# Placement of the modulation (ada) work in the first and second FFN by a per-turn load model, plus wider spacing of the down-projection residuals

A Trainium2 kernel in Tile, reviewed for correctness before it was run.

## The reference

~~~python
import jax, jax.numpy as jnp
from jax import lax
import numpy as np
D_MODEL = 2048
BATCH = 1
SEQ = 256
DEPTH = 1
N_SUB = 3
D_FF = 5632
POOL_WINDOWS = (2, 4, 8, 16)
POOL_GROUPS = len(POOL_WINDOWS)
POOL_GROUP_W = D_MODEL // 8
POOL_W = POOL_GROUPS * POOL_GROUP_W
HEAD_DIM = 64
N_HEADS = 16
N_KV_HEADS = 2
GQA_GROUP = N_HEADS // N_KV_HEADS
WINDOW = 128
BLK = 128
NUM_BUCKETS = 32
MAX_EXACT = NUM_BUCKETS // 2
REL_MAX_DIST = 128
EPS = 1e-6
NEG_INF = -1e30
IN_SPLITS = (POOL_W, N_HEADS * HEAD_DIM, N_KV_HEADS * HEAD_DIM, N_KV_HEADS * HEAD_DIM, D_MODEL, D_MODEL)
IN_W = sum(IN_SPLITS)
kernel_name = "hybrid_pool_swa_gated_macaron_block"
def rms_norm(x, g):
    xf = x.astype(jnp.float32)
    y = xf * lax.rsqrt(jnp.mean(xf * xf, axis=-1, keepdims=True) + EPS)
    return (y * g.astype(jnp.float32)).astype(x.dtype)
def modulate(h, shift, scale):
    return h * (1 + scale) + shift
def swiglu(h, w_gu, w_down):
    g, u = jnp.split(h @ w_gu, 2, axis=-1)
    return (jax.nn.silu(g) * u) @ w_down
def multiscale_pool(u, pool_mix, pool_scale):
    B, S, _ = u.shape
    uf = u.astype(jnp.float32).reshape(B, S, POOL_GROUPS, POOL_GROUP_W)
    cs = jnp.pad(jnp.cumsum(uf, axis=1), ((0, 0), (1, 0), (0, 0), (0, 0)))
    t1 = np.arange(1, S + 1)
    outs = []
    for gi, w in enumerate(POOL_WINDOWS):
        lo = np.maximum(t1 - w, 0)
        cnt = np.minimum(t1, w).astype(np.float32)[None, :, None]
        win_sum = cs[:, 1:, gi] - cs[:, lo, gi]
        outs.append(win_sum / cnt - uf[:, :, gi])
    pooled = jnp.stack(outs, axis=2).astype(u.dtype)
    mixed = jnp.einsum('bsgc,gcd->bsgd', pooled, pool_mix)
    return mixed.reshape(B, S, POOL_W) * pool_scale
def rel_bucket_band():
    ql = np.arange(BLK)[:, None]
    j = np.arange(2 * BLK)[None, :]
    n = np.clip(BLK + ql - j, 0, None)
    nf = np.maximum(n, 1).astype(np.float32)
    large = MAX_EXACT + (np.log(nf / MAX_EXACT) / np.log(REL_MAX_DIST / MAX_EXACT)
                         * (NUM_BUCKETS - MAX_EXACT)).astype(np.int32)
    large = np.minimum(large, NUM_BUCKETS - 1)
    return np.where(n < MAX_EXACT, n, large).astype(np.int32)
def band_mask(nb):
    qpos = (np.arange(nb)[:, None, None] * BLK + np.arange(BLK)[None, :, None])
    kpos = ((np.arange(nb)[:, None, None] - 1) * BLK + np.arange(2 * BLK)[None, None, :])
    dist = qpos - kpos
    return (dist >= 0) & (dist < WINDOW) & (kpos >= 0)
def swa_sink_attention(q, k, v, q_gain, k_gain, sinks, rel_bias):
    B, S = q.shape[:2]
    nb = S // BLK
    q = rms_norm(q, q_gain)
    k = rms_norm(k, k_gain)
    qb = q.reshape(B, nb, BLK, N_KV_HEADS, GQA_GROUP, HEAD_DIM)
    def band(t):
        tb = t.reshape(B, nb, BLK, N_KV_HEADS, HEAD_DIM)
        prev = jnp.pad(tb, ((0, 0), (1, 0), (0, 0), (0, 0), (0, 0)))[:, :nb]
        return jnp.concatenate([prev, tb], axis=2)
    kband, vband = band(k), band(v)
    logits = jnp.einsum('bnqkgd,bnjkd->bnkgqj', qb, kband).astype(jnp.float32) * (HEAD_DIM ** -0.5)
    bias = rel_bias.astype(jnp.float32)[rel_bucket_band()]
    bias = jnp.transpose(bias, (2, 0, 1)).reshape(N_KV_HEADS, GQA_GROUP, BLK, 2 * BLK)
    logits = logits + bias
    mask = band_mask(nb)[None, :, None, None]
    logits = jnp.where(mask, logits, NEG_INF)
    sink = jnp.broadcast_to(sinks.astype(jnp.float32).reshape(1, 1, N_KV_HEADS, GQA_GROUP, 1, 1),
                            logits.shape[:-1] + (1,))
    p = jax.nn.softmax(jnp.concatenate([logits, sink], axis=-1), axis=-1)[..., :-1]
    out = jnp.einsum('bnkgqj,bnjkd->bnqkgd', p.astype(v.dtype), vband)
    return out.reshape(B, S, N_HEADS * HEAD_DIM)
def setup_inputs(seed: int = 0) -> dict:
    key = jax.random.key(seed)
    ks = jax.random.split(key, 24)
    L = DEPTH
    def dense(k, shape, fan_in):
        return jax.random.normal(k, shape, jnp.float32) * (fan_in ** -0.5)
    def gain(k, shape, s=0.05):
        return 1.0 + s * jax.random.normal(k, shape, jnp.float32)
    return {
        "x": jax.random.normal(ks[0], (BATCH, SEQ, D_MODEL), jnp.float32),
        "c": jax.random.normal(ks[1], (BATCH, D_MODEL), jnp.float32),
        "w_ada": dense(ks[2], (L, D_MODEL, 3 * N_SUB * D_MODEL), D_MODEL),
        "b_ada": 0.02 * jax.random.normal(ks[3], (L, 3 * N_SUB * D_MODEL), jnp.float32),
        "g_ffn1": gain(ks[4], (L, D_MODEL)),
        "w_ffn1_gu": dense(ks[5], (L, D_MODEL, 2 * D_FF), D_MODEL),
        "w_ffn1_down": dense(ks[6], (L, D_FF, D_MODEL), D_FF),
        "g_mix": gain(ks[7], (L, D_MODEL)),
        "w_in": dense(ks[8], (L, D_MODEL, IN_W), D_MODEL),
        "pool_mix": dense(ks[9], (L, POOL_GROUPS, POOL_GROUP_W, POOL_GROUP_W), POOL_GROUP_W),
        "pool_scale": gain(ks[10], (L, POOL_W), 0.1),
        "w_pool_up": dense(ks[11], (L, POOL_W, D_MODEL), POOL_W),
        "q_gain": gain(ks[12], (L, HEAD_DIM)),
        "k_gain": gain(ks[13], (L, HEAD_DIM)),
        "sinks": jax.random.normal(ks[14], (L, N_HEADS), jnp.float32),
        "rel_bias": 0.5 * jax.random.normal(ks[15], (NUM_BUCKETS, N_HEADS), jnp.float32),
        "w_attn_up": dense(ks[16], (L, N_HEADS * HEAD_DIM, D_MODEL), N_HEADS * HEAD_DIM),
        "w_o": dense(ks[17], (L, D_MODEL, D_MODEL), D_MODEL),
        "g_ffn2": gain(ks[18], (L, D_MODEL)),
        "w_ffn2_gu": dense(ks[19], (L, D_MODEL, 2 * D_FF), D_MODEL),
        "w_ffn2_down": dense(ks[20], (L, D_FF, D_MODEL), D_FF),
    }
def reference(x, c, w_ada, b_ada, g_ffn1, w_ffn1_gu, w_ffn1_down, g_mix, w_in, pool_mix,
              pool_scale, w_pool_up, q_gain, k_gain, sinks, rel_bias, w_attn_up, w_o,
              g_ffn2, w_ffn2_gu, w_ffn2_down):
    B, S, D = x.shape
    split_idx = [int(s) for s in np.cumsum(IN_SPLITS)[:-1]]
    for l in range(DEPTH):
        mod = (jax.nn.silu(c) @ w_ada[l] + b_ada[l]).reshape(B, 3 * N_SUB, 1, D)
        h = modulate(rms_norm(x, g_ffn1[l]), mod[:, 0], mod[:, 1])
        x = x + 0.5 * mod[:, 2] * swiglu(h, w_ffn1_gu[l], w_ffn1_down[l])
        h = modulate(rms_norm(x, g_mix[l]), mod[:, 3], mod[:, 4])
        z = h @ w_in[l]
        u_pool, q, k, v, ga, gb = jnp.split(z, split_idx, axis=-1)
        y_pool = multiscale_pool(u_pool, pool_mix[l], pool_scale[l]) @ w_pool_up[l]
        y_attn = swa_sink_attention(
            q.reshape(B, S, N_HEADS, HEAD_DIM),
            k.reshape(B, S, N_KV_HEADS, HEAD_DIM),
            v.reshape(B, S, N_KV_HEADS, HEAD_DIM),
            q_gain[l], k_gain[l], sinks[l], rel_bias) @ w_attn_up[l]
        merged = jax.nn.sigmoid(ga) * y_pool + jax.nn.sigmoid(gb) * y_attn
        x = x + mod[:, 5] * (merged @ w_o[l])
        h = modulate(rms_norm(x, g_ffn2[l]), mod[:, 6], mod[:, 7])
        x = x + 0.5 * mod[:, 8] * swiglu(h, w_ffn2_gu[l], w_ffn2_down[l])
    return x
_drawn_inputs = setup_inputs
def setup_inputs(seed=0):
    import zlib
    import numpy as np
    out = dict(_drawn_inputs(seed))
    spreads = {}
    factors = {'g_ffn1': 2.735,
     'g_mix': 3.112,
     'q_gain': 8.0,
     'k_gain': 8.0,
     'sinks': 21.376,
     'g_ffn2': 3.079}
    for name, (base, spread) in spreads.items():
        noise = np.random.default_rng([zlib.crc32(name.encode()), seed]).standard_normal(out[name].shape)
        drawn = base * np.exp(spread * noise) if base else spread * noise
        out[name] = __import__('jax').numpy.asarray(drawn.astype(out[name].dtype))
    for name, factor in factors.items():
        out[name] = (out[name] * factor).astype(out[name].dtype)
    return out
~~~

## The kernel before

This version passed the check below.

Parts that the change does not touch are left out, as marked.

~~~python
from collections import deque
from contextlib import ExitStack
import concourse.bass as bass
import concourse.tile as tile
from concourse import mybir
from concourse._compat import with_exitstack
from concourse.masks import make_identity
F32 = mybir.dt.float32
F32R = mybir.dt.float32r
BF16 = mybir.dt.bfloat16
AF = mybir.ActivationFunctionType
ALU = mybir.AluOpType
AX = mybir.AxisListType
P = 128
D = 2048
S = 256
T = S // P
DFF = 5632
KD = D // P
KF = DFF // P
NH, NKV, HD = 16, 2, 64
POOL_WINDOWS = (2, 4, 8, 16)
PW = 1024
GW = 256
EPS = 1e-6
NEG = -1e30
CW = 512
SW = 1024
NB = 32
TOE = 384
RAW = 6
T2 = 3
TAIL = 4
NS = 7
LAG = 2
@with_exitstack
def trunk_layer(ctx, tc, x, c, w_ada, b_ada, g_ffn1, w_ffn1_gu, w_ffn1_down, g_mix, w_in,
                pool_mix, pool_scale, w_pool_up, q_gain, k_gain, sinks, rel_bias, w_attn_up,
                w_o, g_ffn2, w_ffn2_gu, w_ffn2_down, pool_w, onehot, out):
    nc = tc.nc
    pool = lambda name, bufs=1, **kw: ctx.enter_context(tc.tile_pool(name=name, bufs=bufs, **kw))
    const = pool("const")
    sb = pool("sb")
    ps = pool("ps", space=bass.MemoryType.PSUM)
    dram = pool("dram", space=bass.MemoryType.DRAM)
    uid = [0]
    def nm(s):
        uid[0] += 1
        return f"{s}_{uid[0]}"
    def t_(shape, tag, bufs=1, dt=F32):
        return sb.tile(list(shape), dt, tag=tag, bufs=bufs, name=nm(tag))
    cur, rr, held = [0], [0], set()
    def bank_at(i, shape):
        return ps.tile(list(shape), F32, tag=f"bank{i}", name=nm("bank"))
    def bank(shape=(P, CW)):
        for _ in range(4):
            rr[0] = (rr[0] + 1) % 4
            i = (1 - cur[0]) * 4 + rr[0]
            if i not in held:
                return bank_at(i, shape)
        raise RuntimeError("no bank free in the written order")
    ident = const.tile([P, P], F32, name="ident")
    make_identity(nc, ident)
    ones_f = const.tile([P, P], F32, name="ones_f")
    nc.gpsimd.memset(ones_f, 1.0)
    ones = const.tile([P, P], F32R, name="ones")
    nc.vector.tensor_copy(ones, ones_f)
    x_sb = const.tile([P, T, D], F32, name="x_sb")
    KG, KB = 3 * KD + PW // P, 6 * KD
    gcol = const.tile([P, KG], F32, name="gcol")
    bcol = const.tile([P, KB], F32, name="bcol")
    psc = gcol[:, 3 * KD:]
    cs = const.tile([P, KD], F32, name="cs")
    late, plan, pushed, done = deque(), {}, [0], [0]
    def turn_():
        for f in late.popleft():
            f()
        for f in plan.pop(done[0], ()):
            f()
        done[0] += 1
    def push(f):
        late.append([f])
        pushed[0] += 1
        while len(late) > LAG:
            turn_()
    def drain():
        while late:
            turn_()
    def at(n, f, first=False):
        fs = plan.setdefault(max(n, done[0]), [])
        fs.insert(0, f) if first else fs.append(f)
    ada_v = w_ada[0].rearrange("(k p) n -> p k n", p=P)
    mcol = const.tile([P, 9, KD], F32, name="mcol")
    gates = {}
    def acc_sum(b, a):
        w = a.shape[1]
        hi = t_([P, w], "t2", T2, F32R)
        lo = t_([P, w], "t2", T2, F32R)
        nc.scalar.copy(hi, a)
        nc.vector.tensor_tensor(lo, a, hi.bitcast(F32), ALU.subtract)
        nc.tensor.matmul(b, ones, hi, start=True, stop=False)
        nc.tensor.matmul(b, ones, lo, start=False, stop=True)
    def mod_col(j, b, c0):
        k, n = c0 // P, b.shape[1] // P
        d = t_([P, n, P], "t2", T2)
        nc.vector.tensor_tensor(d, b.rearrange("p (a q) -> p a q", a=n),
                                ident.unsqueeze(1).to_broadcast([P, n, P]), ALU.mult)
        m = mcol[:, j, k:k + n]
        nc.vector.tensor_reduce(m, d, AX.X, ALU.add)
        i, o = j // 3, j % 3
        bc = bcol[:, (2 * i + o) * KD + k:(2 * i + o) * KD + k + n]
        if o == 0:
            nc.vector.tensor_tensor(m, m, bc, ALU.add)
        else:
            nc.vector.scalar_tensor_tensor(out=m, in0=m, scalar=1.0, in1=bc, op0=ALU.add, op1=ALU.add)
            nc.vector.tensor_tensor(m, m, gcol[:, i * KD + k:i * KD + k + n], ALU.mult)
    def ada_item(j, c0, i, a):
        if i == 0:
            a.append(t_([P, SW], "acc", 2))
            if j % 3 == 2:
                nc.gpsimd.memset(a[0], 0.0)
# ... lines 122 to 124 left out
        for k in range(2):
            sc = cs[:, 2 * i + k:2 * i + k + 1]
            if i == k == 0 and j % 3 != 2:
                nc.vector.tensor_scalar_mul(a[0], raw[:, k, :], sc)
            else:
                nc.vector.scalar_tensor_tensor(out=a[0], in0=raw[:, k, :], scalar=sc, in1=a[0],
                                               op0=ALU.mult, op1=ALU.add)
        if i < 7:
            return
        for o in range(0, SW, CW):
            b = bank()
            acc_sum(b, a[0][:, o:o + CW])
            if j % 3 == 2:
                if j not in gates:
                    gates[j] = t_([P, D], "gate", 1)
                nc.scalar.activation(gates[j][:, c0 + o:c0 + o + CW], b, AF.Copy, scale=1.0 if j == 5 else 0.5)
            else:
                mod_col(j, b, c0 + o)
    side, sidec = [], [0, 0]
    def ada_side(js, rate):
        sidec[:] = [0, rate]
        for j, c0 in js:
            a = []
            side.extend(lambda j=j, c0=c0, i=i, a=a: ada_item(j, c0, i, a) for i in range(8))
    def flush():
        while side:
            side.pop(0)()
    def ada_plan(js, n0, rate):
        x = [n0]
        def sums(j, c0, a, n):
            hl_ = []
            def halves(o):
                hi, lo = t_([P, CW], "t2", T2, F32R), t_([P, CW], "t2", T2, F32R)
                nc.scalar.copy(hi, a[0][:, o:o + CW])
                nc.vector.tensor_tensor(lo, a[0][:, o:o + CW], hi.bitcast(F32), ALU.subtract)
                hl_[:] = [hi, lo]
            def use(o):
                b = bank()
                nc.tensor.matmul(b, ones, hl_[0], start=True, stop=False)
                nc.tensor.matmul(b, ones, hl_[1], start=False, stop=True)
                if j % 3 == 2:
                    if j not in gates:
                        gates[j] = t_([P, D], "gate", 1)
                    nc.scalar.activation(gates[j][:, c0 + o:c0 + o + CW], b, AF.Copy, scale=1.0 if j == 5 else 0.5)
                else:
                    mod_col(j, b, c0 + o)
            for i in range(2):
                at(n + 2 * i, lambda i=i: halves(i * CW))
                at(n + 2 * i + 1, lambda i=i: use(i * CW))
        for j, c0 in js:
            a, r = [], []
            for kk in range(KD):
                def go(j=j, c0=c0, kk=kk, a=a, r=r):
                    if kk == 0:
                        a.append(t_([P, SW], "acc", 2))
                        if j % 3 == 2:
                            nc.gpsimd.memset(a[0], 0.0)
                            nc.sync.dma_start(a[0][0:1, :], b_ada[0:1, j * D + c0:j * D + c0 + SW])
                    if kk % 2 == 0:
                        r[:] = [t_([P, 2, SW], "raw", RAW)]
                        nc.sync.dma_start(r[0], ada_v[:, kk:kk + 2, j * D + c0:j * D + c0 + SW])
                    sc = cs[:, kk:kk + 1]
                    if kk == 0 and j % 3 != 2:
                        nc.vector.tensor_scalar_mul(a[0], r[0][:, 0, :], sc)
                    else:
                        nc.vector.scalar_tensor_tensor(out=a[0], in0=r[0][:, kk % 2, :], scalar=sc, in1=a[0],
                                                       op0=ALU.mult, op1=ALU.add)
                at(int(x[0]), go)
                x[0] += 1 / rate
            sums(j, c0, a, int(x[0]))
    class Set:
        def __init__(self, w, nk, cols, stat, flip=True, late=False):
            self.w, self.nk, self.stat = w, nk, stat
            c0, cw = self.cols = cols
            self.chunks = [(o, min(CW, cw - o)) for o in range(0, cw, CW)]
            self.flip, self.late, self.banks = flip, late, None
            if not late:
                self.take()
        def take(self):
            if self.flip:
                cur[0] = 1 - cur[0]
            if self.late:
                held.update(range(cur[0] * 4, cur[0] * 4 + 4))
                self.group = cur[0]
            self.banks = [[bank_at(cur[0] * 4 + 2 * t + i, (P, w)) for i, (_, w) in enumerate(self.chunks)]
                          for t in range(T)]
        def load(self, k0, n):
            c0, cw = self.cols
            raw = t_([P, n, cw], "raw", RAW)
            nc.sync.dma_start(raw, self.w[k0 * P:(k0 + n) * P, c0:c0 + cw].rearrange("(k p) n -> p k n", p=P))
            return raw
        def prep(self, k, raw_k, extra=False, fine=False):
            c0, cw = self.cols
            if extra:
                wx = t_([P, 2, cw], "sg", 1, F32R)
                wh, wl = wx[:, 0, :], wx[:, 1, :]
            else:
                wh = t_([P, cw], "wh", 3, F32R)
                wl = t_([P, cw], "wl", 3, F32R)
            nc.scalar.copy(wh, raw_k)
            step = CW if fine else cw
            for o in range(0, cw, step):
                e = slice(o, o + step)
                nc.vector.tensor_tensor(wl[:, e], raw_k[:, e], wh[:, e].bitcast(F32), ALU.subtract)
            return k, wh, wl, self.stat(k)
        def mm(self, item, t, chunks=None, k0=0, k1=None):
            k, wh, wl, (hi, lo) = item
            if self.banks is None:
                self.take()
            first, last = k == k0, k == (self.nk if k1 is None else k1) - 1
            sl = slice(t * P, (t + 1) * P)
            ch = [(i, slice(*self.chunks[i])) for i in range(len(self.chunks))]
            ch = [(i, slice(o.start, o.start + o.stop)) for i, o in ch if chunks is None or i in chunks]
            for i, o in ch:
                nc.tensor.matmul(self.banks[t][i], hi[:, sl], wh[:, o], start=first, stop=False)
            for i, o in ch:
                nc.tensor.matmul(self.banks[t][i], lo[:, sl], wh[:, o], start=False, stop=False)
            for i, o in ch:
                nc.tensor.matmul(self.banks[t][i], hi[:, sl], wl[:, o], start=False, stop=last)
        def free(self, t, i):
            held.discard(self.group * 4 + 2 * t + i)
            return self.banks[t][i]
        def pushes(self, ka, kb, k0=0, k1=None):
            grp = min(2 * SW // self.cols[1], 4)
            for a in range(ka, kb, grp):
                raw = self.load(a, min(grp, kb - a))
                for k in range(a, min(a + grp, kb)):
                    item = self.prep(k, raw[:, k - a, :])
                    push(lambda item=item: [self.mm(item, t, None, k0, k1) for t in range(T)])
        def step(self, k, raw_k, k0=0, k1=None):
            item = self.prep(k, raw_k)
            for t in range(T):
                self.mm(item, t, None, k0, k1)
    def run(s, hooks=None, k0=0, k1=None):
        grp = min(2 * SW // s.cols[1], 4)
        k1 = s.nk if k1 is None else k1
        for ka in range(k0, k1, grp):
            n = min(grp, k1 - ka)
# ... lines 263 to 271 left out
        return s.banks
    def pair_T(src, f0, dst_fn):
        b = bank()
        for f in range(2):
# ... lines 276 to 278 left out
    ssq = const.tile([P, T, 5], F32, name="ssq")
    nc.gpsimd.memset(ssq, 2 * EPS)
    st = const.tile([P, 8, T], F32, name="st")
# ... lines 282 to 303 left out
    def h_T(xn):
# ... lines 305 to 307 left out
        return b
    def h_mod(b, n, t, jb, hh, hl, fine=False, fs=range(4)):
        h = t_([P, 4, P], "t2", T2)
        ks = [(f, 4 * n + f) for f in fs]
# ... lines 312 to 321 left out
        if not fine:
            e = d(4 * n, 4)
            nc.scalar.copy(hh[e], h)
            nc.vector.tensor_tensor(hl[e], h, hh[e].bitcast(F32), ALU.subtract)
    def h_tok(n, t, jb, hh, hl):
        h_mod(h_T(scaled(n, t)), n, t, jb, hh, hl)
    def new_h():
        return t_([P, KD, S], "hh", 1, F32R), t_([P, KD, S], "hl", 1, F32R)
    def split_stat(src, kept=None):
        cache = {}
        def halves(hi, lo, k, n):
# ... lines 333 to 347 left out
        return stat
    def residual(banks, c0, jgate, after, toks=range(T), chunks=range(2)):
        for t in toks:
            for i in chunks:
                cs_ = slice(c0 + i * CW, c0 + (i + 1) * CW)
                y = t_([P, CW], "t2", T2)
                nc.vector.tensor_tensor(y, banks[t][i], gates[jgate][:, cs_], ALU.mult)
                nc.vector.tensor_tensor(x_sb[:, t, cs_], x_sb[:, t, cs_], y, ALU.add)
                after(t, (c0 + i * CW) // CW)
    def sqrt_table():
        nc.scalar.activation(st[:, 6, 0:1], ssq[:, 1, 1:2], AF.Sqrt)
    def tail(s, c0, jgate, after):
        items = []
        for ka in range(s.nk - TAIL, s.nk, 2):
            raw = s.load(ka, 2)
            for k in range(2):
                items.append(s.prep(ka + k, raw[:, k, :], extra=len(items) == TAIL - 1, fine=True))
        for i in range(2):
            for it in items:
                s.mm(it, 0, (i,))
        residual(s.banks, c0, jgate, after, (0,))
        yield
        for i in range(2):
            for it in items:
                s.mm(it, 1, (i,))
        residual(s.banks, c0, jgate, after, (1,), (0,))
        yield
        residual(s.banks, c0, jgate, after, (1,), (1,))
    def transition(s, c0, jgate, jb, nxt):
        tl = tail(s, c0, jgate, sumsq)
        next(tl)
        rstd(0)
        xn = scaled(0, 0)
        next(tl)
        hh, hl = new_h()
        h_mod(h_T(xn), 0, 0, jb, hh, hl, True)
        n = nxt(lambda k: (hh[:, k, :], hl[:, k, :]))
        items = []
        for ka in range(0, TAIL, 2):
            raw = n.load(ka, 2)
            for k in range(2):
                items.append(n.prep(ka + k, raw[:, k, :], extra=len(items) == TAIL - 1, fine=True))
            if ka == 0:
                next(tl, None)
                rstd(1)
                xn = scaled(0, 1)
        for it in items:
            n.mm(it, 0)
        h_mod(h_T(xn), 0, 1, jb, hh, hl, True)
        for t in range(T):
            h_tok(1, t, jb, hh, hl)
        for it in items:
            n.mm(it, 1)
        ht = lambda m: (lambda: [h_tok(m, t, jb, hh, hl) for t in range(T)])
        run(n, {4: ht(2), 8: ht(3)}, TAIL)
        return n.banks, hh, hl
    def turn_T(src, f0, n, actT, at_blocks, at_moves):
        z = []
        def blocks(t):
            if not z:
                z.append(t_([P, T, n], "raw", RAW))
            nc.vector.transpose(z[0][:, t, :], src[:, t, 0:n])
        def move(i, j):
            k, m = f0 // P, n // P
            nc.scalar.copy(actT[32 * j:32 * j + 32, k:k + m, :].rearrange("p k (t i r) -> p k t i r", t=T, i=4)[:, :, :, i, :],
                           z[0][32 * i:32 * i + 32].rearrange("p t (k j r) -> p k t j r", j=4, r=32)[:, :, :, j, :])
        for t in range(T):
            at(at_blocks(t), lambda t=t: blocks(t))
        for q in range(16):
            at(at_moves(q), lambda q=q: move(q // 4, q % 4))
    def ffn(w_gu, w_down, hh, hl, actT, f0, sg, g, jgate, after, js, rate):
        stat = lambda k: (hh[:, k, :], hl[:, k, :])
        tk = [(t, i) for t in range(T) for i in range(2)]
        def silus(sg, banks):
            for t, i in tk:
                if i * CW < sg.shape[2]:
                    nc.scalar.activation(sg[:, t, i * CW:(i + 1) * CW], banks(t, i), AF.Silu)
        if g is not None:
            sg = t_([P, T, SW], "sg", 1)
            silus(sg, lambda t, i: g[t][i])
        ada_plan(js, pushed[0], rate)
        while f0 < DFF:
            fw = min(SW, DFF - f0)
            if sg is None:
                s = Set(w_gu, KD, (f0, fw), stat, late=True)
                s.pushes(0, KD)
                sg = t_([P, T, fw], "sg", 1)
                late[-1].append(lambda s=s, sg=sg: silus(sg, s.free))
            s = Set(w_gu, KD, (DFF + f0, fw), stat, late=True)
            s.pushes(0, KD)
            def times(t, i, s=s, sg=sg):
                a = sg[:, t, i * CW:(i + 1) * CW]
                nc.vector.tensor_tensor(a, s.free(t, i), a, ALU.mult)
            e = pushed[0] - 1
            for q, (t, i) in enumerate((t, i) for t in range(T) for i in range(len(s.chunks))):
                at(e + q // 2, lambda t=t, i=i, times=times: times(t, i), True)
            u = 2 if f0 + fw < DFF < f0 + fw + SW else 1
            turn_T(sg, f0, fw, actT, lambda t: e + u * (2 + t), lambda q: e + u * (5 + q))
            sg = None
            f0 += fw
        kept = (*new_h(), {})
        s = Set(w_down, KF, (0, SW), split_stat(actT, kept), late=True)
        s.pushes(0, KF)
        e = pushed[0] - 1
        for q, (t, i) in enumerate(tk):
            at(e + q, lambda t=t, i=i, s=s: (s.free(t, i), residual(s.banks, 0, jgate, after, (t,), (i,))), True)
        if jgate == 2:
            at(e + 4, sqrt_table)
        s = Set(w_down, KF, (SW, SW), split_stat(actT, kept), late=True)
        s.pushes(0, KF - TAIL, 0, KF)
        drain()
        for n in sorted(plan):
            for f in plan.pop(n):
                f()
        held.clear()
        return s
    order = tc.manual_schedule()
    order.__enter__()
    c_row = t_([KD, P], "t2", T2)
    nc.sync.dma_start(c_row, c[0].rearrange("(k p) -> k p", p=P))
    for t in range(T):
        nc.sync.dma_start(x_sb[:, t, :], x[0, t * P:(t + 1) * P, :])
    grow = t_([KG, P], "t2", T2)
    for i, g in enumerate((g_ffn1, g_mix, g_ffn2, pool_scale)):
        n = g.shape[1] // P
        nc.gpsimd.dma_start(grow[i * KD:i * KD + n, :], g[0].rearrange("(k p) -> k p", p=P))
    brow = t_([KB, P], "t2", T2)
    for i in range(3):
        nc.gpsimd.dma_start(brow[2 * KD * i:2 * KD * (i + 1), :],
                            b_ada[0, 3 * i * D:(3 * i + 2) * D].rearrange("(k p) -> k p", p=P))
    def ada_load(c0, w, k0):
        nk = SW // w
        raw = t_([P, nk, 2, w], "raw", RAW)
        for j in (1, 0):
            nc.sync.dma_start(raw[:, :, j, :], ada_v[:, k0:k0 + nk, j * D + c0:j * D + c0 + w])
        return raw
    def ada_acc(acc, r, kk, first):
        sc = cs[:, kk:kk + 1]
        if first:
            nc.vector.tensor_scalar_mul(acc, r, sc)
        else:
            nc.vector.scalar_tensor_tensor(out=acc, in0=r, scalar=sc, in1=acc, op0=ALU.mult, op1=ALU.add)
    def ada_col(k, n, j, sums):
        m = mcol[:, j, k:k + n]
        if j == 0:
            nc.vector.tensor_tensor(m, sums, bcol[:, k:k + n], ALU.add)
        else:
            nc.vector.scalar_tensor_tensor(out=m, in0=sums, scalar=1.0, in1=bcol[:, KD + k:KD + k + n],
                                           op0=ALU.add, op1=ALU.add)
            nc.vector.tensor_tensor(m, m, gcol[:, k:k + n], ALU.mult)
    def x_row(k):
        xn = t_([P, T, 2 * P], "t2", T2)
        for t in range(T):
            nc.scalar.activation(xn[:, t, :], x_sb[:, t, k * P:(k + 2) * P], AF.Copy, scale=st[:, 4, t:t + 1])
        return xn
    def x_T(xn, b):
        for f in range(2):
            for t in range(T):
                nc.tensor.transpose(b[:, f, t * P:(t + 1) * P], xn[:, t, f * P:(f + 1) * P], ident)
        return b
    def h_pair(b, k):
        h = t_([P, 2, S], "t2", T2)
        for f in range(2):
            nc.scalar.activation(h[:, f, :], b[:, f, :], AF.Identity, scale=mcol[:, 1, k + f:k + f + 1],
                                 bias=mcol[:, 0, k + f:k + f + 1])
        nc.scalar.copy(hh[:, k:k + 2, :], h)
        nc.vector.tensor_tensor(hl[:, k:k + 2, :], h, hh[:, k:k + 2, :].bitcast(F32), ALU.subtract)
    actT = t_([P, KF, S], "big", 1)
    region = lambda a: actT[:, a:a + 8, :].rearrange("p a b -> p (a b)").rearrange("p (t n) -> p t n", t=T)
    part = [region(a) for a in (0, 24, 8, 32, 16)] + [t_([P, T, SW], "gate", 1), t_([P, T, SW], "sg", 1)]
    cols = [(i // 2 * SW + (0 if i % 2 or i == NS - 1 else DFF), SW) for i in range(NS)]
    xT_sb = actT[:, 40:44, :]
    hh, hl = new_h()
    hstat = lambda k: (hh[:, k, :], hl[:, k, :])
    braw = [ada_load(0, 2 * P, k0) for k0 in (0, 4, 8, 12)]
    cb = bank_at(4, (P, KD))
    nc.tensor.transpose(cb, c_row, ident[:KD, :KD])
    nc.scalar.activation(cs, cb, AF.Silu)
    bsum = [[bank_at(2 * j + a, (P, 1)) for a in range(2)] for j in range(2)]
    acc0 = t_([P, 2, 2 * P], "acc", 2)
    def first_pe(kk, j):
        for a in range(2):
            nc.tensor.matmul(bsum[j][a], braw[kk // 4][:, kk % 4, j, a * P:(a + 1) * P], cs[:, kk:kk + 1],
                             start=kk == 0, stop=False)
    def first_dve(k0):
        for kk in range(k0 + 1, k0 + 4):
            ada_acc(acc0, braw[k0 // 4][:, kk - k0], kk, kk == 1)
    for t in range(T):
        for n in range(4):
# ... lines 537 to 559 left out
    for j in (1, 0):
        for kk in range(13, KD):
            ada_acc(acc0[:, j], braw[3][:, kk - 12, j], kk, False)
        first_pe(12, j)
        for a in range(2):
            nc.tensor.matmul(bsum[j][a], acc0[:, j, a * P:(a + 1) * P], ones_f[:, 0:1], start=False, stop=True)
        for a in range(2):
            ada_col(a, 1, j, bsum[j][a])
    segs = [(i, 0, 2) for i in range(6)] + [(6, 0, 6)] + [(i, 2, 6) for i in (5, 4, 3, 2, 1)] + [(0, 2, 10)]
    segs += [(i, 6, 10) for i in range(1, 6)] + [(6, 6, KD)] + [(i, 10, KD) for i in (5, 4, 3, 2, 1, 0)]
    def evac(i, k0, k1, s, t, c_):
        e = slice(c_ * CW, (c_ + 1) * CW)
        a, b = part[i][:, t, e], s.free(t, c_)
        if k0 == 0:
            nc.scalar.copy(a, b)
        else:
            nc.vector.tensor_tensor(a, b, a, ALU.add)
        if k1 == KD:
            if i % 2 or i == NS - 1:
                nc.scalar.activation(a, a, AF.Silu)
            else:
                g = part[i + 1][:, t, e]
                nc.vector.tensor_tensor(g, a, g, ALU.mult)
    for k, n0, rate, e in ((2, 0, 4 / 3, 12), (6, 16, 0.84, 36), (10, 36, 0.7, 60), (14, 58, 1.5, 70)):
        n = 2 if k == 14 else 4
        nk = SW // (n * P)
        acc, raw = [], []
        def rows(kk, k=k, n=n, nk=nk, acc=acc, raw=raw):
            if kk == 0:
                acc.append(t_([P, 2, n * P], "acc", 2))
            if kk % nk == 0:
                raw[:] = [ada_load(k * P, n * P, kk)]
            ada_acc(acc[0], raw[0][:, kk % nk], kk, kk == 0)
        def end(k=k, n=n, acc=acc):
            b = bank((P, 2, n))
            for j in (1, 0):
                for a in range(n):
                    nc.tensor.matmul(b[:, j, a:a + 1], acc[0][:, j, a * P:(a + 1) * P], ones_f[:, 0:1],
                                     start=True, stop=True)
            for j in (1, 0):
                ada_col(k, n, j, b[:, j, :])
        for kk in range(KD):
            at(n0 + int(kk / rate), lambda rows=rows, kk=kk: rows(kk))
        at(e, end)
        for q in range(k, k + n, 2):
            if q < 6:
                at(e + q // 4, lambda q=q: h_pair(xT_sb[:, q - 2:q, :], q))
            else:
                xn, o = [], (q - k) // 2
                at(e - 1 + o, lambda q=q, xn=xn: xn.append(x_row(q)))
                at(e + 1, lambda q=q, xn=xn: h_pair(x_T(xn[0], bank((P, 2, S))), q))
    n0 = 0
    for i, k0, k1 in segs:
        s = Set(w_ffn1_gu[0], KD, cols[i], hstat, late=True)
        if n0 == 0:
            raw = t_([P, 2, SW], "raw", RAW)
            for k in range(2):
                nc.sync.dma_start(raw[:, k, :], w_ffn1_gu[0][k * P:(k + 1) * P, cols[i][0]:cols[i][0] + SW])
            h = t_([P, 2, S], "t2", T2)
            for f in range(2):
                nc.scalar.activation(h[:, f, :], b0[:, f, :], AF.Identity, scale=mcol[:, 1, f:f + 1],
                                     bias=mcol[:, 0, f:f + 1])
                nc.scalar.copy(hh[:, f, :], h[:, f, :])
                nc.vector.tensor_tensor(hl[:, f, :], h[:, f, :], hh[:, f, :].bitcast(F32), ALU.subtract)
                item = s.prep(f, raw[:, f, :])
                push(lambda item=item, s=s: [s.mm(item, t, None, 0, 2) for t in range(T)])
        else:
            s.pushes(k0, k1, k0, k1)
        n0 = pushed[0] - 1
        for q, (t, c_) in enumerate((t, c_) for t in range(T) for c_ in range(2)):
            at(n0 + (q // 2 if k1 > 2 else 0), lambda i=i, k0=k0, k1=k1, s=s, t=t, c_=c_: evac(i, k0, k1, s, t, c_), True)
        if k1 == KD and i in (4, 2, 0):
            turn_T(part[i + 1], i // 2 * SW, SW, actT, lambda t: n0 + 2 + t, lambda q: n0 + 5 + q // 2 * (2 if i else 1))
    s = ffn(w_ffn1_gu[0], w_ffn1_down[0], hh, hl, actT, NS // 2 * SW, part[NS - 1], None, 2, sumsq,
            [(j, c) for j in (2, 4, 3) for c in (0, SW)] + [(7, 0)], 0.78)
    order.__exit__(None, None, None)
    WI = w_in[0]
    QO, KO, UO, GA, GB = PW, PW + NH * HD, 0, PW + NH * HD + 2 * NKV * HD, PW + NH * HD + 2 * NKV * HD + D
    rel = const.tile([NB + 1, NH], F32, name="rel")
    nc.gpsimd.memset(rel[NB:NB + 1, :], NEG)
    nc.sync.dma_start(rel[0:NB, :], rel_bias)
    oh = t_([NB + 1, TOE], "t2", T2)
    nc.sync.dma_start(oh, onehot)
    toe = dram.tile([NH, TOE], F32, name="toe")
    def toeplitz():
        bt = bank((P, TOE))
        nc.tensor.matmul(bt[:NH, :], rel, oh, start=True, stop=True)
        rt = t_([NH, TOE], "t2", T2)
        nc.vector.tensor_copy(rt, bt[:NH, :])
        nc.sync.dma_start(toe, rt)
    toeplitz()
    sink = const.tile([P, NH], F32, name="sink")
    nc.sync.dma_start(sink, sinks[0:1, :].to_broadcast([P, NH]))
    gq = const.tile([P, 2], F32, name="gq")
# ... lines 654 to 657 left out
    flip = const.tile([P, P], F32, name="flip")
# ... lines 659 to 661 left out
    def carve(o, *shape):
        n = 1
        for s_ in shape:
            n *= s_
        assert o + n <= KF * S
        a = big[:, o:o + n]
        if len(shape) == 2:
            return a.rearrange("p (a b) -> p a b", b=shape[1])
        return a.rearrange("p (a b c) -> p a b c", b=shape[1], c=shape[2])
    def evac(banks, dst):
        for t in range(T):
            for i, b in enumerate(banks[t]):
                w = b.shape[1]
                nc.scalar.copy(dst[:, t, i * CW:i * CW + w], b)
    b, hh, hl = transition(s, SW, 2, 3, lambda stat: Set(WI, KD, (QO, PW), stat, flip=False))
    big = t_([P, KF * S], "big", 1)
    q_sb = carve(0, T, PW)
    mixT = carve(0, 8, S)
# ... lines 680 to 693 left out
    NQK = NH + NKV
    qs = const.tile([P, 6, T, NQK], F32, name="qs")
    def qk_norm():
# ... lines 697 to 710 left out
        for a in range(0, 8, 2):
            def dst(f0, b):
                nc.scalar.activation(qT[:, f0:f0 + 2, :].rearrange("p a b -> p (a b)"), b, AF.Copy, scale=gq[:, 0:1])
            pair_T(lambda t, f: q_sb[:, t, f * P:(f + 1) * P], a, dst)
# ... lines 715 to 727 left out
    HB = 4
    am = const.tile([P, 8, 2, HB], F32, name="am")
# ... lines 730 to 759 left out
    def heads_out(h0):
# ... lines 761 to 769 left out
        for hf in range(2):
# ... lines 771 to 773 left out
            nc.tensor.matmul(b1[r], vR[:, 0, vs], pT[:, 1, hf::2, :], start=False, stop=True)
            nc.tensor.matmul(b0[r], vR[:, 0, vs], pT[:, 2, hf::2, :], start=True, stop=True)
        a = h0 // 2
        nc.vector.tensor_copy(attnT[:, a:a + 2, P:2 * P], b1)
        nc.vector.tensor_copy(attnT[:, a:a + 2, 0:P], b0)
    def pooling():
        pT_ = t_([P, 8, S], "sg", 1)
        for a in range(0, 8, 2):
            b = bank((P, 2, S))
            g = a // 2
            for f in range(2):
                lhs = lambda t: u_sb[:, t, (a + f) * P:(a + f + 1) * P]
                nc.tensor.matmul(b[:, f, :], lhs(0), poolw[:, g, 0:S], start=True, stop=False)
                nc.tensor.matmul(b[:, f, P:S], lhs(1), poolw[:, g, S:TOE], start=False, stop=True)
            nc.vector.tensor_copy(pT_[:, a:a + 2, :], b)
        pm = t_([P, 8, GW], "raw", RAW)
# ... lines 790 to 798 left out
    evac(run(Set(WI, KD, (UO, PW), hstat), {6: qk_norm}), u_sb)
    def sig(banks, s):
        for t in range(T):
            for i in range(2):
                nc.scalar.activation(s[:, t, i * CW:(i + 1) * CW], banks[t][i], AF.Sigmoid)
        return s
    H = lambda f, h0: (lambda: f(h0))
    hk = {1: pooling, 3: H(heads, 0), 9: lambda: (heads_out(0), heads(4)), 15: H(heads_out, 4)}
    hk2 = {1: H(heads, 8), 7: lambda: (heads_out(8), heads(12)), 13: H(heads_out, 12)}
    for half_ in range(2):
# ... lines 809 to 811 left out
        for t in range(T):
            for i in range(2):
                a = sa[:, t, i * CW:(i + 1) * CW]
                nc.vector.tensor_tensor(a, yp[t][i], a, ALU.mult)
        sgb = sig(run(Set(WI, KD, (GB + c0, SW), hstat), hk2 if half_ == 0 else None), t_([P, T, SW], "sg", 1))
        ya = run(Set(w_attn_up[0], 8, (c0, SW), split_stat(attnT)))
        for t in range(T):
# ... lines 819 to 822 left out
        def tr(sgb=sgb, half_=half_):
            def dst(f, b):
                k = half_ * 8 + f
                nc.scalar.copy(mT[:, k:k + 2, :].rearrange("p a b -> p (a b)"), b)
            for f in range(0, 8, 2):
                pair_T(lambda t, f: sgb[:, t, f * P:(f + 1) * P], f, dst)
        hk = {3: tr}
    residual(run(Set(w_o[0], KD, (0, SW), split_stat(mT)), hk), 0, 5, sumsq)
    sqrt_table()
    s = Set(w_o[0], KD, (SW, SW), split_stat(mT))
    run(s, None, 0, KD - TAIL)
    flush()
    ov = out[0].rearrange("(t p) d -> p t d", p=P)
    def store(t, n):
        nc.sync.dma_start(ov[:, t, n * CW:(n + 1) * CW], x_sb[:, t, n * CW:(n + 1) * CW])
    g, hh, hl = transition(s, SW, 5, 6, lambda stat: Set(w_ffn2_gu[0], KD, (0, SW), stat, flip=False))
    actT = t_([P, KF, S], "big", 1)
    with tc.manual_schedule():
        s = ffn(w_ffn2_gu[0], w_ffn2_down[0], hh, hl, actT, 0, None, g, 8, store, [(8, 0), (8, SW)], 0.25)
    for _ in tail(s, SW, 8, store):
        pass
_INS = ['x', 'c', 'w_ada', 'b_ada', 'g_ffn1', 'w_ffn1_gu', 'w_ffn1_down', 'g_mix', 'w_in', 'pool_mix',
        'pool_scale', 'w_pool_up', 'q_gain', 'k_gain', 'sinks', 'rel_bias', 'w_attn_up', 'w_o',
        'g_ffn2', 'w_ffn2_gu', 'w_ffn2_down']
_OUTS = [((1, S, D), 'float32')]
def _shape_constants():
    import numpy as np
    pw = np.zeros((4, P, TOE), np.float32)
    for g, w in enumerate(POOL_WINDOWS):
        full = np.zeros((S, S), np.float64)
        for t in range(S):
            lo = max(t + 1 - w, 0)
            full[lo:t + 1, t] = 1.0 / min(t + 1, w)
            full[t, t] -= 1.0
        pw[g, :, 0:S] = full[0:P]
        pw[g, :, S:] = full[P:, P:]
    n = np.arange(TOE) - (P - 1)
# ... lines 860 to 864 left out
    for a in range(TOE):
        oh[bucket[a] if 0 <= n[a] < 128 else NB, a] = 1.0
    return pw, oh
def kernel(**inputs):
    import numpy as _np
# ... lines 870 to 872 left out
    from concourse.bass_utils import run_bass_kernel_spmd as _run
    nc = _bacc.Bacc("TRN2", target_bir_lowering=False, num_devices=1)
    arrays, args = {}, []
    for name in _INS:
        a = _np.ascontiguousarray(inputs[name])
        arrays[f"in_{name}_dram"] = a
        args.append(nc.dram_tensor(f"in_{name}_dram", a.shape, _mybir.dt.from_np(a.dtype), kind="ExternalInput").ap())
    for name, a in zip(("pool_w", "onehot"), _shape_constants()):
        arrays[f"const_{name}_dram"] = a
        args.append(nc.dram_tensor(f"const_{name}_dram", a.shape, _mybir.dt.from_np(a.dtype), kind="ExternalInput").ap())
    for i, (shape, dtype) in enumerate(_OUTS):
        dt = _mybir.dt.from_np(_np.dtype(dtype))
        args.append(nc.dram_tensor(f"out_{i}_dram", shape, dt, kind="ExternalOutput").ap())
    with _tile.TileContext(nc) as tc:
        trunk_layer(tc, *args)
    r = _run(nc, [arrays], core_ids=[0])
    return r.results[0]["out_0_dram"]
~~~

## The change

The hand-set start turns and rates for the weighted sums of `w_ada` are replaced by a small load model. `will` books the time each turn already spends, and `spread` puts an ada row wherever a turn has room left under `ROOM`. The last three of the four column blocks that feed the first FFN's `hh`/`hl`, and the later gate and modulation blocks, then fill the lighter turns instead of colliding with evacuations, transposes and residuals. The first down set's residuals are also spaced two turns apart, so they no longer land on consecutive turns.

~~~diff
--- before.py
+++ after.py
@@ -32,8 +32,9 @@
 T2 = 3
 TAIL = 4
 NS = 7
 LAG = 2
+ROOM = 2.25
 @with_exitstack
 def trunk_layer(ctx, tc, x, c, w_ada, b_ada, g_ffn1, w_ffn1_gu, w_ffn1_down, g_mix, w_in,
                 pool_mix, pool_scale, w_pool_up, q_gain, k_gain, sinks, rel_bias, w_attn_up,
                 w_o, g_ffn2, w_ffn2_gu, w_ffn2_down, pool_w, onehot, out):
@@ -88,8 +89,20 @@
             turn_()
     def at(n, f, first=False):
         fs = plan.setdefault(max(n, done[0]), [])
         fs.insert(0, f) if first else fs.append(f)
+    busy, room = {}, {}
+    def spread(n, m, cost):
+        out, left = [], 0.0
+        while len(out) < m:
+            left = min(left, 2 * cost) + max(0.0, room.get(n, ROOM) - busy.get(n, 0.0))
+            while left >= cost and len(out) < m:
+                out.append(n)
+                left -= cost
+            n += 1
+        return out
+    def will(n, t):
+        busy[n] = busy.get(n, 0.0) + t
     ada_v = w_ada[0].rearrange("(k p) n -> p k n", p=P)
     mcol = const.tile([P, 9, KD], F32, name="mcol")
     gates = {}
     def acc_sum(b, a):
@@ -148,10 +161,10 @@
             side.extend(lambda j=j, c0=c0, i=i, a=a: ada_item(j, c0, i, a) for i in range(8))
     def flush():
         while side:
             side.pop(0)()
-    def ada_plan(js, n0, rate):
-        x = [n0]
+    def ada_plan(js, n0):
+        _w = spread(n0, len(js) * KD, 1.2); print("ADA", n0, _w); where = iter(_w)
         def sums(j, c0, a, n):
             hl_ = []
             def halves(o):
                 hi, lo = t_([P, CW], "t2", T2, F32R), t_([P, CW], "t2", T2, F32R)
@@ -188,11 +201,11 @@
                         nc.vector.tensor_scalar_mul(a[0], r[0][:, 0, :], sc)
                     else:
                         nc.vector.scalar_tensor_tensor(out=a[0], in0=r[0][:, kk % 2, :], scalar=sc, in1=a[0],
                                                        op0=ALU.mult, op1=ALU.add)
-                at(int(x[0]), go)
-                x[0] += 1 / rate
-            sums(j, c0, a, int(x[0]))
+                n = next(where)
+                at(n, go)
+            sums(j, c0, a, n + 1)
     class Set:
         def __init__(self, w, nk, cols, stat, flip=True, late=False):
             self.w, self.nk, self.stat = w, nk, stat
             c0, cw = self.cols = cols
@@ -414,9 +427,9 @@
         for t in range(T):
             at(at_blocks(t), lambda t=t: blocks(t))
         for q in range(16):
             at(at_moves(q), lambda q=q: move(q // 4, q % 4))
-    def ffn(w_gu, w_down, hh, hl, actT, f0, sg, g, jgate, after, js, rate):
+    def ffn(w_gu, w_down, hh, hl, actT, f0, sg, g, jgate, after, js):
         stat = lambda k: (hh[:, k, :], hl[:, k, :])
         tk = [(t, i) for t in range(T) for i in range(2)]
         def silus(sg, banks):
             for t, i in tk:
@@ -424,9 +437,22 @@
                     nc.scalar.activation(sg[:, t, i * CW:(i + 1) * CW], banks(t, i), AF.Silu)
         if g is not None:
             sg = t_([P, T, SW], "sg", 1)
             silus(sg, lambda t, i: g[t][i])
-        ada_plan(js, pushed[0], rate)
+        n, first = pushed[0], sg is not None
+        for f in range(f0, DFF, SW):
+            u = min(SW, DFF - f) / SW
+            for i in range(KD * (1 if first else 2)):
+                room[n], busy[n] = ROOM * u, busy.get(n, 0.0) + 1.08 * u
+                n += 1
+            first = False
+            for i, v in enumerate((1.2, 1.2, 1.15, 1.15)):
+                will(n - 1 + i * (2 if f + SW < DFF < f + 2 * SW and i > 1 else 1), v * u)
+        for i in range(2 * KF):
+            will(n + i, 1.08 + (0.3 if i < KF or not 4 <= i - KF < 4 + KD else 0.0))
+        for i in range(4):
+            will(n + KF - 1 + 2 * i, 1.2)
+        ada_plan(js, pushed[0])
         while f0 < DFF:
             fw = min(SW, DFF - f0)
             if sg is None:
                 s = Set(w_gu, KD, (f0, fw), stat, late=True)
@@ -449,11 +475,11 @@
         s = Set(w_down, KF, (0, SW), split_stat(actT, kept), late=True)
         s.pushes(0, KF)
         e = pushed[0] - 1
         for q, (t, i) in enumerate(tk):
-            at(e + q, lambda t=t, i=i, s=s: (s.free(t, i), residual(s.banks, 0, jgate, after, (t,), (i,))), True)
+            at(e + 2 * q, lambda t=t, i=i, s=s: (s.free(t, i), residual(s.banks, 0, jgate, after, (t,), (i,))), True)
         if jgate == 2:
-            at(e + 4, sqrt_table)
+            at(e + 8, sqrt_table)
         s = Set(w_down, KF, (SW, SW), split_stat(actT, kept), late=True)
         s.pushes(0, KF - TAIL, 0, KF)
         drain()
         for n in sorted(plan):
@@ -579,10 +605,18 @@
                 nc.scalar.activation(a, a, AF.Silu)
             else:
                 g = part[i + 1][:, t, e]
                 nc.vector.tensor_tensor(g, a, g, ALU.mult)
-    for k, n0, rate, e in ((2, 0, 4 / 3, 12), (6, 16, 0.84, 36), (10, 36, 0.7, 60), (14, 58, 1.5, 70)):
-        n = 2 if k == 14 else 4
+    n0 = 0
+    for i, k0, k1 in segs:
+        n0 += k1 - k0
+        for n in range(n0 - k1 + k0, n0):
+            will(n, 1.08)
+        for q in range(2):
+            will(n0 - 1 + q, (1.2 if k0 else 0.0) + (1.2 if k1 == KD and i in (4, 2, 0) else 0.0))
+            if k1 == KD and i in (4, 2, 0):
+                will(n0 + 1 + q, 1.15)
+    for k, n, n0 in ((2, 4, 0), (6, 4, 14), (10, 4, None), (14, 2, None)):
         nk = SW // (n * P)
         acc, raw = [], []
         def rows(kk, k=k, n=n, nk=nk, acc=acc, raw=raw):
             if kk == 0:
@@ -597,10 +631,15 @@
                     nc.tensor.matmul(b[:, j, a:a + 1], acc[0][:, j, a * P:(a + 1) * P], ones_f[:, 0:1],
                                      start=True, stop=True)
             for j in (1, 0):
                 ada_col(k, n, j, b[:, j, :])
+        where = [int(kk * 0.75) for kk in range(KD)] if k == 2 else spread(e if n0 is None else n0, KD, 1.2 if n == 4 else 0.7)
         for kk in range(KD):
-            at(n0 + int(kk / rate), lambda rows=rows, kk=kk: rows(kk))
+            at(where[kk], lambda rows=rows, kk=kk: rows(kk))
+            will(where[kk], 1.2 if n == 4 else 0.7)
+        e = where[-1] + 1; print("BLK", k, where)
+        will(e, 0.4)
+        will(e + 1, 0.65 * n // 2)
         at(e, end)
         for q in range(k, k + n, 2):
             if q < 6:
                 at(e + q // 4, lambda q=q: h_pair(xT_sb[:, q - 2:q, :], q))
@@ -630,9 +669,9 @@
             at(n0 + (q // 2 if k1 > 2 else 0), lambda i=i, k0=k0, k1=k1, s=s, t=t, c_=c_: evac(i, k0, k1, s, t, c_), True)
         if k1 == KD and i in (4, 2, 0):
             turn_T(part[i + 1], i // 2 * SW, SW, actT, lambda t: n0 + 2 + t, lambda q: n0 + 5 + q // 2 * (2 if i else 1))
     s = ffn(w_ffn1_gu[0], w_ffn1_down[0], hh, hl, actT, NS // 2 * SW, part[NS - 1], None, 2, sumsq,
-            [(j, c) for j in (2, 4, 3) for c in (0, SW)] + [(7, 0)], 0.78)
+            [(j, c) for j in (2, 4, 3) for c in (0, SW)] + [(7, 0)])
     order.__exit__(None, None, None)
     WI = w_in[0]
     QO, KO, UO, GA, GB = PW, PW + NH * HD, 0, PW + NH * HD + 2 * NKV * HD, PW + NH * HD + 2 * NKV * HD + D
     rel = const.tile([NB + 1, NH], F32, name="rel")
@@ -837,9 +876,9 @@
         nc.sync.dma_start(ov[:, t, n * CW:(n + 1) * CW], x_sb[:, t, n * CW:(n + 1) * CW])
     g, hh, hl = transition(s, SW, 5, 6, lambda stat: Set(w_ffn2_gu[0], KD, (0, SW), stat, flip=False))
     actT = t_([P, KF, S], "big", 1)
     with tc.manual_schedule():
-        s = ffn(w_ffn2_gu[0], w_ffn2_down[0], hh, hl, actT, 0, None, g, 8, store, [(8, 0), (8, SW)], 0.25)
+        s = ffn(w_ffn2_gu[0], w_ffn2_down[0], hh, hl, actT, 0, None, g, 8, store, [(8, 0), (8, SW)])
     for _ in tail(s, SW, 8, store):
         pass
 _INS = ['x', 'c', 'w_ada', 'b_ada', 'g_ffn1', 'w_ffn1_gu', 'w_ffn1_down', 'g_mix', 'w_in', 'pool_mix',
         'pool_scale', 'w_pool_up', 'q_gain', 'k_gain', 'sinks', 'rel_bias', 'w_attn_up', 'w_o',
~~~

## The check

The check is the build for the chip, then a run in the instruction-level simulator with its race detector on. The run must end, and the outputs must be finite and agree with the reference within bounds. The ways it can end:

A. it passes
B. a data race: two accesses to the same memory (SBUF, PSUM or DRAM) that nothing orders, a PSUM bank conflict among them
C. a semaphore race: a wait that different increments can meet, or an increment or clear that is not ordered with a wait and can change what the wait sees
D. deadlock or hang: instructions wait on each other for ever, whether the build finds the cycle, the simulator stops, or the run times out
E. NaN or inf turns up in an output or on the way
F. wrong values: finite, but they differ from the reference by more than the check allows
G. a read of memory that was never written or still holds another tile's data, or an access out of bounds
H. the build refuses the kernel: no space, an operand or instruction that the hardware rules do not allow, or a check of the builder such as low-precision accumulation
I. the chip stops the program with an error

## The review, before the run

**Order of work.** `turn_` first runs the pushed matmuls of turn n (`for f in late.popleft()`), then `plan.pop(done[0])`. Under `manual_schedule` this written order decides what a read sees. A column pair `hh[:, k:k+2]` must therefore be written by a plan entry at a turn strictly before the first matmul that uses k.

**Deadlines from `segs`.**
- Six `(i,0,2)` segments take turns 0–11, and `(6,0,6)` takes 12–17.
- Five `(i,2,6)` segments take 18–37, and `(0,2,10)` takes 38–45.
- `(i,6,10)` takes 46–65, and `(6,6,16)` takes 66–75.
- First uses are k=2 at turn 14, k=6 at 42, k=10 at 70 and k=14 at 74.
- For k≥6, `h_pair` runs at `e + 1`, so e may be at most 40, 68 and 72. The old constants 36, 60 and 70 met this.

**Block k=2.** `int(kk * 0.75)` ends at 11, so e=12. The `h_pair` calls run at 12 and 13, before turns 14 and 16. Safe.

**Block k=6, the least trusted place.** `spread(14, 16, 1.2)` runs with 2.25 − 1.08 = 1.17 free per ordinary turn. Nothing is free on turns that also carry an evacuation with `k0 > 0` (21, 22, 25, 26, 29, 30, 33, 34, 37, 38).
- Sixteen rows cost 19.2. Sixteen free turns give 18.72, so seventeen are needed.
- The free turns are 14–20, 23, 24, 27, 28, 31, 32, 35, 36, 39, 40.
- The last row lands at 40, so e=41 and both `h_pair` calls run at 42.
- Turn 42 first issues the seg-0 matmul for k=6, which reads `hi[:, sl]` = `hh[:, 6, ...]`. Nothing has written that part of `hh` yet. It is the first tile of its tag, so the bytes are virgin.

**Later blocks are worse.**
- k=10 starts from e=41. Turns 41 and 42 are partly booked, and its rows run from 43 to 70. That gives e=71 and `h_pair` at 72, while `(6,6,16)` reads k=10 at turn 70.
- k=14 starts at 71 and ends near 85, with `h_pair` near 87, against a first use at 74.

`spread` has no deadline argument and nothing asserts one. Tile sees a read followed by a later write, so it orders the two. There is no race and no cycle, only a matmul on unwritten SBUF, which the simulator holds as NaN.

**Checked and found safe.**
- `acc` (2 slots): each block's rows start after the previous `end`, because `at(e, end)` is appended before the next block's rows. At most two are alive.
- `raw` (6 slots): one ada tile, one weight tile and one or two `z` tiles are live in written order.
- `t2` (3 slots): two `x_row` tiles plus one `h` at `e + 1`, with no other user there. In `ada_plan`, `halves` holds two across one turn and a residual cycles the third. The old schedule already overlapped these at turns 235–238.
- Banks: the previous segment's evacuations are over by turns 38, 66 and 82, so `bank()` finds the other group free at turns 41, 42, 71, 72, 86 and 87. With residuals at `e + 2 * q`, one bank is free from turn e on, so the `RuntimeError` is not reached. The residual reads precede any reuse.
- `gates[2]`: its 32 rows finish around turn 150, long before the first residual at 235. `gates[8]` also has ample time before its first residual at 495.
- `sqrt_table` at `e + 8` follows the last residual at `e + 6`.
- `spread` terminates, since unbooked turns offer 2.25. It returns exactly `len(js) * KD` entries, so `next(where)` never runs dry.
- `n0` is reset to 0 before the segment loop, and closures bind their values by default arguments. The `print` calls are harmless.
- Shapes, dtypes and the accumulate flags `first`/`last` in `mm` are untouched.

The failure should appear at the k=6 matmul of segment 0, as a read of never-written `hh`. The same event could be reported as a NaN on the way.

Chances: A 4%, B 1%, C 1%, D 3%, E 35%, F 3%, G 51%, H 1%, I 1%.

Forecast: G

## The result

The version read memory that it had not written, or went out of bounds.

~~~text
RuntimeError: Attempt to read data for sbuf tensor hh_7_101 (id: 22) accessed memory that's uninitialized
~~~

## The repair

A later version passed the same check. Against the failing version:

~~~diff
--- before.py
+++ after.py
@@ -27,19 +27,19 @@
 CW = 512
 SW = 1024
 NB = 32
 TOE = 384
 RAW = 6
 T2 = 3
 TAIL = 4
 NS = 7
 LAG = 2
-ROOM = 2.25
+ROOM = 2.6
 @with_exitstack
 def trunk_layer(ctx, tc, x, c, w_ada, b_ada, g_ffn1, w_ffn1_gu, w_ffn1_down, g_mix, w_in,
                 pool_mix, pool_scale, w_pool_up, q_gain, k_gain, sinks, rel_bias, w_attn_up,
                 w_o, g_ffn2, w_ffn2_gu, w_ffn2_down, pool_w, onehot, out):
     nc = tc.nc
     pool = lambda name, bufs=1, **kw: ctx.enter_context(tc.tile_pool(name=name, bufs=bufs, **kw))
     const = pool("const")
     sb = pool("sb")
     ps = pool("ps", space=bass.MemoryType.PSUM)
@@ -157,19 +157,19 @@
     def ada_side(js, rate):
         sidec[:] = [0, rate]
         for j, c0 in js:
             a = []
             side.extend(lambda j=j, c0=c0, i=i, a=a: ada_item(j, c0, i, a) for i in range(8))
     def flush():
         while side:
             side.pop(0)()
     def ada_plan(js, n0):
-        _w = spread(n0, len(js) * KD, 1.2); print("ADA", n0, _w); where = iter(_w)
+        _w = spread(n0, len(js) * KD, 1.28); print("ADA", n0, _w); where = iter(_w)
         def sums(j, c0, a, n):
             hl_ = []
             def halves(o):
                 hi, lo = t_([P, CW], "t2", T2, F32R), t_([P, CW], "t2", T2, F32R)
                 nc.scalar.copy(hi, a[0][:, o:o + CW])
                 nc.vector.tensor_tensor(lo, a[0][:, o:o + CW], hi.bitcast(F32), ALU.subtract)
                 hl_[:] = [hi, lo]
             def use(o):
                 b = bank()
@@ -436,27 +436,27 @@
                 if i * CW < sg.shape[2]:
                     nc.scalar.activation(sg[:, t, i * CW:(i + 1) * CW], banks(t, i), AF.Silu)
         if g is not None:
             sg = t_([P, T, SW], "sg", 1)
             silus(sg, lambda t, i: g[t][i])
         n, first = pushed[0], sg is not None
         for f in range(f0, DFF, SW):
             u = min(SW, DFF - f) / SW
             for i in range(KD * (1 if first else 2)):
-                room[n], busy[n] = ROOM * u, busy.get(n, 0.0) + 1.08 * u
+                room[n], busy[n] = ROOM * u, busy.get(n, 0.0) + 1.22 * u
                 n += 1
             first = False
-            for i, v in enumerate((1.2, 1.2, 1.15, 1.15)):
+            for i, v in enumerate((1.36, 1.36, 1.22, 1.22)):
                 will(n - 1 + i * (2 if f + SW < DFF < f + 2 * SW and i > 1 else 1), v * u)
         for i in range(2 * KF):
-            will(n + i, 1.08 + (0.3 if i < KF or not 4 <= i - KF < 4 + KD else 0.0))
+            will(n + i, 1.22 + (0.34 if i < KF or not 4 <= i - KF < 4 + KD else 0.0))
         for i in range(4):
-            will(n + KF - 1 + 2 * i, 1.2)
+            will(n + KF - 1 + 2 * i, 1.36)
         ada_plan(js, pushed[0])
         while f0 < DFF:
             fw = min(SW, DFF - f0)
             if sg is None:
                 s = Set(w_gu, KD, (f0, fw), stat, late=True)
                 s.pushes(0, KD)
                 sg = t_([P, T, fw], "sg", 1)
                 late[-1].append(lambda s=s, sg=sg: silus(sg, s.free))
             s = Set(w_gu, KD, (DFF + f0, fw), stat, late=True)
@@ -604,44 +604,45 @@
             if i % 2 or i == NS - 1:
                 nc.scalar.activation(a, a, AF.Silu)
             else:
                 g = part[i + 1][:, t, e]
                 nc.vector.tensor_tensor(g, a, g, ALU.mult)
     n0 = 0
     for i, k0, k1 in segs:
         n0 += k1 - k0
         for n in range(n0 - k1 + k0, n0):
-            will(n, 1.08)
+            will(n, 1.22)
+            room[n] = 2.75
         for q in range(2):
-            will(n0 - 1 + q, (1.2 if k0 else 0.0) + (1.2 if k1 == KD and i in (4, 2, 0) else 0.0))
+            will(n0 - 1 + q, (1.36 if k0 else 0.0) + (1.36 if k1 == KD and i in (4, 2, 0) else 0.0))
             if k1 == KD and i in (4, 2, 0):
-                will(n0 + 1 + q, 1.15)
+                will(n0 + 1 + q, 1.22)
     for k, n, n0 in ((2, 4, 0), (6, 4, 14), (10, 4, None), (14, 2, None)):
         nk = SW // (n * P)
         acc, raw = [], []
         def rows(kk, k=k, n=n, nk=nk, acc=acc, raw=raw):
             if kk == 0:
                 acc.append(t_([P, 2, n * P], "acc", 2))
             if kk % nk == 0:
                 raw[:] = [ada_load(k * P, n * P, kk)]
             ada_acc(acc[0], raw[0][:, kk % nk], kk, kk == 0)
         def end(k=k, n=n, acc=acc):
             b = bank((P, 2, n))
             for j in (1, 0):
                 for a in range(n):
                     nc.tensor.matmul(b[:, j, a:a + 1], acc[0][:, j, a * P:(a + 1) * P], ones_f[:, 0:1],
                                      start=True, stop=True)
             for j in (1, 0):
                 ada_col(k, n, j, b[:, j, :])
-        where = [int(kk * 0.75) for kk in range(KD)] if k == 2 else spread(e if n0 is None else n0, KD, 1.2 if n == 4 else 0.7)
+        where = [int(kk * 0.75) for kk in range(KD)] if k == 2 else spread(e if n0 is None else n0, KD, 1.28 if n == 4 else 0.78)
         for kk in range(KD):
             at(where[kk], lambda rows=rows, kk=kk: rows(kk))
-            will(where[kk], 1.2 if n == 4 else 0.7)
+            will(where[kk], 1.28 if n == 4 else 0.78)
         e = where[-1] + 1; print("BLK", k, where)
         will(e, 0.4)
         will(e + 1, 0.65 * n // 2)
         at(e, end)
         for q in range(k, k + n, 2):
             if q < 6:
                 at(e + q // 4, lambda q=q: h_pair(xT_sb[:, q - 2:q, :], q))
             else:
                 xn, o = [], (q - k) // 2
~~~

## Which parts matter

Each of these was run through the same check:

- only the part of the repair at lines 36 to 36 (from `ROOM = 2.25`) of the failing version: passed the check
- only the part of the repair at lines 166 to 166 (from `_w = spread(n0, len(js) * KD, 1.2); print("ADA", n0, _w); where = iter`) of the failing version: read memory that it had not written, or went out of bounds, as before
- only the part of the repair at lines 445 to 453 (from `room[n], busy[n] = ROOM * u, busy.get(n, 0.0) + 1.08 * u`) of the failing version: read memory that it had not written, or went out of bounds, as before
- only the part of the repair at lines 613 to 617 (from `will(n, 1.08)`) of the failing version: passed the check
- only the part of the repair at lines 635 to 638 (from `where = [int(kk * 0.75) for kk in range(KD)] if k == 2 else spread(e i`) of the failing version: read memory that it had not written, or went out of bounds, as before

## Why

**The fault.** A column of `hh` that a plan entry writes has to be written at a turn strictly before the first matmul that reads it. This is because `turn_` runs the pushed matmuls first (`for f in late.popleft():`) and only then the plan entries (`for f in plan.pop(done[0], ()):`). The old tuples fixed the end turns e at 12, 36, 60 and 70. The change derives e from the load model with `e = where[-1] + 1`, and `spread` has no deadline.

**Deadlines.** Counting `segs`, the segment `(0, 2, 10)` takes turns 38–45, so k=6 is first read at turn 42. The segment `(6, 6, KD)` takes turns 66–75, so k=10 is first read at 70 and k=14 at 74.

**Arithmetic for the block k=6.**
- An ordinary turn offers 2.25 − 1.08 = 1.17. A turn that also carries an evacuation with `k0 > 0` is booked at 2.28 and offers nothing.
- `spread(14, 16, 1.2)` needs 19.2. Sixteen free turns give 18.72, so it takes seventeen.
- The first row lands at turn 15 and the last at turn 40, so e = 41.
- Both `h_pair` calls are planned at `e + 1` = 42.
- At turn 42 the matmul for k=6 is written first and reads `hi[:, sl]`, which is `hh[:, 6, ...]`. The `h_pair` that fills `hh[:, 6:8]` is written after it.

The message names `hh_7_101`. Counting the printed `t_` calls (three `t2`, then `big`, `gate`, `sg`, `hh`), `hh_7` is the first `hh`, the one `h_pair` fills. The message does not print the column, so k=6 as the first bad read comes from the count of turns above.

The same model is late further on. Block k=10 ends its rows at 70 and writes at 72. Block k=14 ends at 85 and writes at 87.

**The repair, by the runs of its parts.**
- `ROOM = 2.6` alone passed. Free room becomes 1.52 on ordinary turns and 0.32 on evacuation turns. The last rows land at 31, 51 and 64, so the `h_pair` calls come at 33, 53 and 66, ahead of 42, 70 and 74.
- The lines from `will(n, 1.08)` alone passed. With `room[n] = 2.75` and bookings of 1.22 and 1.36, free room is 1.53 and 0.17. The last rows land at 31, 52 and 67, and the writes at 33, 54 and 69.
- Either is enough. Together with the dearer rows (1.28 and 0.78) they give writes at 34, 57 and 71.
- The row costs 1.28 and 0.78 alone failed as before. Dearer rows push k=6 later, to a last row at 41 and `h_pair` at 43.
- The `ada_plan` cost and the `ffn` bookings alone failed as before. Both act inside `ffn`, which is called after the `segs` blocks have been placed, so they have nothing to do with this read.

**Cure or silence.** The repair does cure this kernel: the writes move ahead of the reads in written order, and the checker is not bypassed. The cure rests on tuned numbers, though. With the full repair k=14 is written at 71 against a first read at 74, and still nothing checks the deadline. An assertion that `e + 1` is below 42, 70 and 74 for k = 6, 10 and 14 would state the rule (not run).

**Not settled.** The failing run stopped at its first bad read, so the late writes for k=10 and k=14 are counted, not observed. The version with only `ROOM` changed passed, so the rest of the change, the `e + 2 * q` residual spacing included, showed this check no fault on the schedule which that constant gives.

## On a chip

Yes. The matmuls would multiply whatever bytes lie in `hh` and `hl` for the unwritten columns, and the first FFN's gate and up sums would then be wrong; nothing shown says that the chip reports such a read. This rests on the code's written order; nothing shown says what unwritten SBUF holds on a chip.

## The review in hindsight

The forecast and the cause were both right. The deciding step was to turn `segs` into deadlines ("First uses are k=2 at turn 14, k=6 at 42, k=10 at 70 and k=14 at 74") and then run `spread` with its own constants: "Sixteen rows cost 19.2. Sixteen free turns give 18.72, so seventeen are needed." With `turn_` running matmuls before plan entries, the tie at turn 42 became a read before the write.

The review also noted that the tile is the first of its tag. The message's `hh_7` agrees by count. It saw that `spread` has no deadline argument, which is the root of the fault.

One detail to add: the review listed seventeen free turns, and sixteen of them receive a row. Turn 14 offers 1.17, below 1.2, so the first row lands at 15; the last at 40 is unaffected.

## What to carry to other kernels

When fixed schedule slots are replaced by a computed placement, list each consumer's first-use turn and compute where the producer ends with the real constants. The old constants carried deadlines that the new code may not know. Check also which side of a turn runs first: here a producer planned at the consumer's own turn is already too late. A budget just short of the cost per turn (1.17 against 1.2) pushed the first row back a whole turn, which by the count moved the write of k=6 from turn 41 to 42; here a change of one constant decided whether the kernel passed.
